# A change to a kernel

A Trainium2 kernel in Tile. Each change is traced through the code before it is run; then its result is given, and at the end why.

## The inputs

From the reference program:

~~~python
D_MODEL = 1024
BATCH = 1
SEQ = 2048
DEPTH = 1
DEC_BATCH = 8
DEC_SEQ = 16
PAST_LEN = 1024
CHUNK = 64
D_SSM = D_MODEL // 2
SSM_CH = 16
SSM_GROUPS = D_SSM // SSM_CH
SSM_STATE = 64
D_ATTN = D_MODEL - D_SSM
HEAD_DIM = 64
N_HEADS = D_ATTN // HEAD_DIM
PAST_CHUNKS = 8
BAND = PAST_CHUNKS + 1
REL_CLIP = 128
N_REL = 2 * REL_CLIP + 1
EPS = 1e-6
NEG_INF = -1e30
DT_MIN = 1e-3
DT_MAX = 1e-1
SPLITS = [D_SSM, 2 * D_SSM, 2 * D_SSM + D_ATTN, 2 * D_SSM + 2 * D_ATTN, 2 * D_SSM + 3 * D_ATTN]
D_IN = 2 * D_SSM + 4 * D_ATTN
kernel_name = "hymba_s5_chunkband_stream_step"
_drawn_inputs = setup_inputs
def setup_inputs(seed: int = 0) -> dict:
    key = jax.random.key(seed)
    ks = jax.random.split(key, 24)
    f32 = jnp.float32
    kv_rows = min(PAST_CHUNKS * CHUNK, PAST_LEN)
    nrm = lambda k, shp: jax.random.normal(k, shp, f32)
    a_im_base = math.pi * jnp.arange(SSM_STATE, dtype=f32)
    return {
        "x_prompt": nrm(ks[0], (BATCH, SEQ, D_MODEL)),
        "x_sample": nrm(ks[1], (DEC_BATCH, DEC_SEQ, D_MODEL)),
        "cache_k": nrm(ks[2], (DEPTH, DEC_BATCH, kv_rows, N_HEADS, HEAD_DIM)),
        "cache_v": nrm(ks[3], (DEPTH, DEC_BATCH, kv_rows, N_HEADS, HEAD_DIM)),
        "state_ssm_re": 0.1 * nrm(ks[4], (DEPTH, DEC_BATCH, SSM_GROUPS, SSM_STATE)),
        "state_ssm_im": 0.1 * nrm(ks[5], (DEPTH, DEC_BATCH, SSM_GROUPS, SSM_STATE)),
        "norm_gain": 1.0 + 0.05 * nrm(ks[6], (DEPTH, D_MODEL)),
        "w_in": nrm(ks[7], (DEPTH, D_MODEL, D_IN)) * D_MODEL ** -0.5,
        "ssm_a_re": -0.5 + 0.01 * nrm(ks[8], (DEPTH, SSM_GROUPS, SSM_STATE)),
        "ssm_a_im": a_im_base + 0.01 * nrm(ks[9], (DEPTH, SSM_GROUPS, SSM_STATE)),
        "ssm_b_re": nrm(ks[10], (DEPTH, SSM_GROUPS, SSM_STATE, SSM_CH)) * (2 * SSM_CH) ** -0.5,
        "ssm_b_im": nrm(ks[11], (DEPTH, SSM_GROUPS, SSM_STATE, SSM_CH)) * (2 * SSM_CH) ** -0.5,
        "ssm_c_re": nrm(ks[12], (DEPTH, SSM_GROUPS, SSM_CH, SSM_STATE)) * SSM_STATE ** -0.5,
        "ssm_c_im": nrm(ks[13], (DEPTH, SSM_GROUPS, SSM_CH, SSM_STATE)) * SSM_STATE ** -0.5,
        "ssm_d": nrm(ks[14], (DEPTH, SSM_GROUPS, SSM_CH)),
        "ssm_log_dt": jax.random.uniform(ks[15], (DEPTH, SSM_GROUPS), f32, math.log(DT_MIN), math.log(DT_MAX)),
        "w_glu": nrm(ks[16], (DEPTH, D_SSM, 2 * D_SSM)) * D_SSM ** -0.5,
        "q_norm_gain": 1.0 + 0.05 * nrm(ks[17], (DEPTH, HEAD_DIM)),
        "k_norm_gain": 1.0 + 0.05 * nrm(ks[18], (DEPTH, HEAD_DIM)),
        "rel_bias": 0.1 * nrm(ks[19], (DEPTH, N_HEADS, N_REL)),
        "w_out": nrm(ks[20], (DEPTH, D_MODEL, D_MODEL)) * D_MODEL ** -0.5,
    }
def setup_inputs(seed=0):
    import zlib
    import numpy as np
    out = dict(_drawn_inputs(seed))
    spreads = {}
    factors = {'ssm_a_re': 3.896,
     'ssm_c_re': 4.059,
     'ssm_c_im': 3.899,
     'q_norm_gain': 8.0,
     'rel_bias': 8.0}
    for name, (base, spread) in spreads.items():
        noise = np.random.default_rng([zlib.crc32(name.encode()), seed]).standard_normal(out[name].shape)
        drawn = base * np.exp(spread * noise) if base else spread * noise
        out[name] = __import__('jax').numpy.asarray(drawn.astype(out[name].dtype))
    for name, factor in factors.items():
        out[name] = (out[name] * factor).astype(out[name].dtype)
    return out
~~~

## The kernel

This version passes the check below. Parts that the changes do not touch are left out, as marked.

~~~python
import math
from contextlib import ExitStack
import concourse.bass as bass
import concourse.tile as tile
from concourse import mybir
F32 = mybir.dt.float32
F32R = mybir.dt.float32r
I32 = mybir.dt.int32
AF = mybir.ActivationFunctionType
OP = mybir.AluOpType
AX = mybir.AxisListType
PSUM = bass.MemoryType.PSUM
DRAM = bass.MemoryType.DRAM
NT = 17
TILES = [16] + list(range(16))
NG, CH, NS = 32, 16, 64
# ... lines 17 to 26 left out
def fv(ap):
    return ap.bitcast(F32)
def ap_of(t, offset, pat):
    return bass.AP(tensor=t.tensor, offset=t.offset + offset, ap=pat)
class Build:
# ... lines 32 to 35 left out
    def pool(self, st, name, bufs=1, side="left", space=None):
        kw = {"name": name, "bufs": bufs}
        if space is not None:
            kw["space"] = space
        if space is not DRAM:
            kw["side"] = side
        return st.enter_context(self.tc.tile_pool(**kw))
    def consts(self, st):
# ... lines 44 to 46 left out
        self.pst = self.pool(st, "pst", bufs=1, space=PSUM)
        d = self.pool(st, "dram", space=DRAM)
        self.u_d = d.tile([NT * 128, 512], F32, name="u_d")
        self.y_d = d.tile([NT * 128, 512], F32, name="y_d")
# ... lines 51 to 54 left out
        self.ga_d = d.tile([NT * 128, 512], F32, name="ga_d")
        self.gs_d = d.tile([NT * 128, 512], F32, name="gs_d")
        self.mt_d = d.tile([NT, 128, 8, 128], F32, name="mt_d")
# ... lines 58 to 71 left out
        self.ss = c.tile([128, NT], F32, name="ss")
        self.rstd = c.tile([128, NT], F32, name="rstd")
        self.hrstd = c.tile([128, NT], F32, name="hrstd")
# ... lines 75 to 86 left out
    def open_fg(self, st):
# ... lines 88 to 92 left out
        for ps in range(3):
            for gi in range(2):
                c = 512 * self.NAMES.index(self.PASSES[ps][gi])
                self.chunks += [((ps, gi, k), I["w_in"][128 * k:128 * k + 128, c:c + 512], k) for k in range(8)]
# ... lines 97 to 112 left out
    def conv_w(self):
# ... lines 114 to 117 left out
        raw = self.raws.pop(n)
        hi = self.wp.tile([128, 512], F32R, tag="whi", name="whi", bufs=16)
        lo = self.wp.tile([128, 512], F32R, tag="wlo", name="wlo", bufs=16)
        if k is None:
            nc.scalar.activation(out=hi, in_=raw, func=AF.Copy)
            nc.vector.tensor_sub(lo, raw, fv(hi))
        else:
            gcol = self.gain[:, k:k + 1]
            nc.scalar.activation(out=hi, in_=raw, func=AF.Copy, scale=gcol)
            nc.vector.scalar_tensor_tensor(lo, raw, gcol, fv(hi), op0=OP.mult, op1=OP.subtract)
        self.W[key] = (hi, lo)
# ... lines 129 to 131 left out
    def tick(self):
        self.step += 1
        while self.cq and self.step >= self.cq[0]:
            self.cq.pop(0)
            self.conv_w()
        while self.later and self.later[0][0] <= self.step:
            self.later.pop(0)[2]()
    def defer(self, n, fn):
        self.nd += 1
        self.later.append((self.step + n, self.nd, fn))
        self.later.sort(key=lambda e: e[:2])
# ... lines 143 to 148 left out
    def inproj(self):
# ... lines 150 to 155 left out
        seq = [(ps, t) for ps in range(3) for t in TILES]
# ... lines 157 to 161 left out
        def dma_h(i):
            if i >= len(seq):
                return
            ps, t = seq[i]
            raw = hp.tile([128, 8, 128], F32, tag="xraw", name="xraw", bufs=1)
            nc.sync.dma_start(raw, I["xT"][t])
            XR[i] = raw, load_tok(t) if ps == 0 else None
# ... lines 169 to 174 left out
        def conv_h(i):
            raw = XR[i][0]
            hi = hp.tile([128, 8, 128], F32R, tag="hhi", name="hhi")
            lo = hp.tile([128, 8, 128], F32R, tag="hlo", name="hlo")
            nc.scalar.activation(out=hi, in_=raw, func=AF.Copy)
            def rest():
                nc.vector.tensor_sub(lo, raw, fv(hi))
                xt = XR.pop(i)[1]
                if xt is not None:
                    sumsq(seq[i][1], xt)
                dma_h(i + 1)
            self.defer(2, rest)
            return hi, lo
        def rows(t):
            return slice(t * 128, (t + 1) * 128)
        def store(n, dst, src):
            self.defer(n, lambda: nc.sync.dma_start(dst, src))
        def ev_plain(g, t, z):
            r = self.rstd[:, t:t + 1]
            if g == "v" and t < 16:
                w = ev.tile([128, NH, 2, 64], F32R, tag="vhl", name="vhl", bufs=1)
                z3 = z.rearrange("p (h d) -> p h d", h=NH)
                nc.scalar.activation(out=w[:, :, 0], in_=z3, func=AF.Copy, scale=r)
                self.defer(1, lambda: nc.vector.scalar_tensor_tensor(w[:, :, 1], z3, r, fv(w[:, :, 0]), op0=OP.mult,
                                                                     op1=OP.subtract))
                store(4, self.vp_d[rows(t)], fv(w))
# ... lines 201 to 203 left out
            if g == "u":
                nc.scalar.activation(out=o, in_=z, func=AF.Copy, scale=r)
# ... lines 206 to 210 left out
                else:
                    store(3, self.vs_d, o)
                    store(3, self.O["vs"], o)
        def ev_norm(g, t, z):
            r = self.rstd[:, t:t + 1]
            zs = ev.tile([128, 512], F32, tag="zs", name="zs")
            sq = ev.tile([128, 512], F32, tag="sq", name="sq", bufs=1)
            s8 = ev.tile([128, 8], F32, tag="s8", name="s8")
            nc.scalar.activation(out=sq, in_=z, func=AF.Square, scale=r)
            nc.scalar.activation(out=zs, in_=z, func=AF.Copy, scale=r)
            z3 = zs.rearrange("p (h d) -> p h d", h=8)
            def power():
                nc.vector.tensor_reduce(s8, sq.rearrange("p (h d) -> p h d", h=8), axis=AX.X, op=OP.add)
                nc.gpsimd.tensor_scalar(s8, s8, 1.0 / 64, EPS, op0=OP.mult, op1=OP.add)
                nc.gpsimd.tensor_tensor(out=s8, in0=s8, in1=self.nhalf, op=OP.pow)
            def scale():
                nc.vector.tensor_mul(z3, z3, s8[:, :, None].to_broadcast([128, 8, 64]))
                if g == "k" and t >= 12:
                    o = ev.tile([128, 512], F32, tag="plain", name="plain")
                    nc.gpsimd.tensor_tensor(out=o.rearrange("p (h d) -> p h d", h=8), in0=z3,
                                            in1=self.kgrow[:, None, :].to_broadcast([128, 8, 64]), op=OP.mult)
                    store(4, self.O["kp"][(t - 12) * 128:(t - 11) * 128] if t < 16 else self.O["ks"], o)
            def turn():
                pt = self.pst.tile([128, 4, 128], F32, tag="tr", name="pt")
                for m in range(4):
                    nc.tensor.transpose(pt[:, m], zs[:, m * 128:(m + 1) * 128], self.ident)
                gcol = (self.kg2 if g == "k" else self.qg2)[:, 0:1]
                if t == 16:
                    o = ev.tile([128, 4, 128], F32, tag="kt", name="kt", bufs=1)
                    nc.scalar.activation(out=o, in_=pt, func=AF.Copy, scale=gcol)
                    store(2, self.ksd if g == "k" else self.qsd, o)
                    return
                hi = ev.tile([128, 4, 128], F32R, tag="kt", name="kth", bufs=1)
                lo = ev.tile([128, 4, 128], F32R, tag="ktl", name="ktl", bufs=1)
                nc.scalar.activation(out=hi, in_=pt, func=AF.Copy, scale=gcol)
                self.defer(2, lambda: nc.vector.scalar_tensor_tensor(lo, pt, gcol, fv(hi), op0=OP.mult,
                                                                     op1=OP.subtract))
                for x, o in enumerate((hi, lo)):
# ... lines 249 to 256 stand in the diff
            o = ev.tile([128, 512], F32, tag="plain", name="plain")
            h = self.hrstd[:, t:t + 1]
            nc.scalar.activation(out=th, in_=z, func=AF.Tanh, scale=h)
            nc.vector.tensor_scalar(xs, z, h, None, op0=OP.mult)
            self.defer(1, lambda: nc.vector.scalar_tensor_tensor(o, th, 1.0, xs, op0=OP.add, op1=OP.mult))
            def put():
                nc.sync.dma_start((self.ga_d if g == "ga" else self.gs_d)[rows(t)], o)
                self.flags[g, t] = True
            self.defer(4, put)
        EV = {"u": ev_plain, "v": ev_plain, "k": ev_norm, "q": ev_norm, "ga": ev_silu, "gs": ev_silu}
        x0 = ExitStack()
        p0 = self.pool(x0, "x0")
        raw = [p0.tile([128, 8, 128], F32, name=f"raw{j}") for j in range(2)]
        tok = [p0.tile([128, 1024], F32, name=f"tok{j}") for j in range(2)]
        H0 = [[hp.tile([128, 8, 128], F32R, tag=f"h{x}", name=f"h{x}") for x in ("hi", "lo")] for _ in range(2)]
        def quarter(j, q):
            c = slice(2 * q, 2 * q + 2)
            hi, lo = H0[j]
            nc.scalar.activation(out=hi[:, c], in_=raw[j][:, c], func=AF.Copy)
            nc.vector.tensor_sub(lo[:, c], raw[j][:, c], fv(hi[:, c]))
        n = 0
        for q in range(4):
            for j in range(2):
                nc.sync.dma_start(raw[j][:, 2 * q:2 * q + 2], I["xT"][TILES[j]][:, 2 * q:2 * q + 2])
                if n < self.NR:
                    self.load_w(n)
                    n += 1
        warm = self.pst.tile([128, 4, 128], F32, tag="tr", name="warm")
        for _ in range(self.WARM):
            nc.tensor.transpose(warm[:, 0], self.ident, self.ident)
        for q in range(4):
            for j in range(2):
                quarter(j, q)
                self.conv_w()
                if q == 0:
                    nc.sync.dma_start(tok[j], x3[TILES[j]])
        z0 = [self.psm.tile([128, 512], F32, tag="mm", name="z"),
              self.pst.tile([128, 4, 128], F32, tag="tr", name="z0").rearrange("p a b -> p (a b)")]
# ... lines 295 to 316 left out
        for ps in range(3):
            for ti, t in enumerate(TILES):
                if ps == 0 and ti < 2:
                    continue
                last = ti == NT - 1
                if last:
                    self.due(self.step + 4, 1.25, 16 if ps < 2 else 8)
                for gi in range(2):
                    g = passes[ps][gi]
                    z = self.psm.tile([128, 512], F32, tag="mm", name="z")
                    for k in range(8):
                        self.busy = bool(self.cq)
                        self.mm3(z, hs[0][:, k], hs[1][:, k], W[ps, gi, k], k == 0, k == 7)
                        if gi == 0 and k == 1:
                            if ps == 2 and last:
                                while not self.flags.get("y"):
                                    yield 500
                                self.glu_load(TILES[0])
                            else:
                                nxt = conv_h(ps * NT + ti + 1)
                        self.tick()
                        if ps == 2 and last and gi == 1 and k == 3:
# ... lines 339 to 343 left out
            if ps == 0:
                xst.close()
            if ps == 0:
                self.defer(2, lambda: self.flags.update(u=True))
    def exp_dve(self, pool, out, x, w):
# ... lines 349 to 358 left out
        ts(k, k, MAGIC, None, op0=OP.subtract)
# ... lines 360 to 372 left out
        stt(out, p, 1.0, fv(ki), op0=OP.add, op1=OP.mult)
        yield self.C_PREP
    def s5(self):
# ... lines 376 to 380 left out
        ps = self.pool(st, "s5ps", side="right", space=PSUM)
# ... lines 382 to 406 left out
        pst = ExitStack()
        pp = self.pool(pst, "s5p", side="right")
# ... lines 409 to 438 left out
        lh = fv(lhr)
        ll, a, ra, e, th, tl = tiny("ll"), tiny("a"), tiny("ra"), tiny("e"), tiny("th"), tiny("tl")
        tt(ll, li, lh, op=OP.subtract)
        ts(a, lh, ch, None, op0=OP.mult)
        ts(ra, a, MAGIC, MAGIC, op0=OP.add, op1=OP.subtract)
        yield self.C_PREP
        tt(a, a, ra, op=OP.subtract)
# ... lines 446 to 452 left out
        ts(th, th, MAGIC12, MAGIC12, op0=OP.add, op1=OP.subtract)
        tt(tl, a, th, op=OP.subtract)
# ... lines 455 to 458 left out
        for lo, n, base, step in ((0, 9, 0, 1), (9, 16, 8, 8), (25, 16, 0, 128)):
            nc.gpsimd.iota(NV[:, lo:lo + n], pattern=[[step, n]], base=base, channel_multiplier=0,
# ... lines 461 to 468 left out
        ts(r, f, MAGIC, MAGIC, op0=OP.add, op1=OP.subtract)
        yield 500
        tt(f, f, r, op=OP.subtract)
# ... lines 472 to 476 left out
        for out, sft in ((g, 0.0), (f, 0.25)):
# ... lines 478 to 480 left out
            ts(r, f, MAGIC, MAGIC, op0=OP.add, op1=OP.subtract)
            yield 500
            tt(r, f, r, op=OP.subtract)
# ... lines 484 to 486 left out
            nc.scalar.activation(out=out, in_=r, func=AF.Sin, scale=2.0 * math.pi)
# ... lines 488 to 508 left out
        ts(nr, ArD[:, :, 1], 1.0, None, op0=OP.subtract)
# ... lines 510 to 523 left out
        tt(fi, fi, t0, op=OP.subtract)
# ... lines 525 to 540 left out
        tt(Xs, Xs, T1, op=OP.subtract)
# ... lines 542 to 552 left out
        tt(AH0s, AH0s, T2, op=OP.subtract)
        yield 500
        pst.close()
        while not self.flags.get("u"):
# ... lines 557 to 559 left out
        for i in range(2):
            t = cp2 = mp.tile([128, GB, 128], F32, name=f"T{i}", bufs=1)
            nc.gpsimd.memset(t, 0.0)
            Tm.append(t)
# ... lines 564 to 566 left out
        def build_a(b):
# ... lines 568 to 573 left out
            tt(ca, ca, tmp, op=OP.subtract)
# ... lines 575 to 583 left out
        def build_b(b):
            gs = slice(b * GB, (b + 1) * GB)
            pv = ps.tile([128, GB, 128], F32, tag="ut", name="pv")
# ... lines 587 to 589 left out
            nc.scalar.activation(out=vb, in_=pv, func=AF.Copy)
            VB[b] = vb
        def build_c(b):
            pk = ps.tile([16, GB, 128], F32, tag="ut", name="pk")
# ... lines 594 to 602 left out
        def build_e(b):
            kr = KR.pop(b)
# ... lines 605 to 609 left out
        U, P, UT, HP = {}, {}, {}, {}
# ... lines 611 to 615 left out
        def perm_u(b, i):
            n = BLK[i][1]
            u = U.pop((b, i))
            o = mp.tile([128, GB, L, CH], F32, tag="P", name="P")
            src = u[0:n].rearrange("p j (g h) -> p g j h", g=GB)
            nc.scalar.activation(out=o[0:n], in_=src, func=AF.Copy)
            P[b, i] = o.rearrange("p g j h -> p g (j h)")
        def step_a(b, i):
# ... lines 624 to 630 left out
            p = ps.tile([128, GB, 128], F32, tag="ut", name="ut")
            o = P.pop((b, i))
            for g in range(GB):
                nc.tensor.transpose(p[:, g, 0:n], o[0:n, g], self.ident[0:n, 0:n])
            nc.scalar.activation(out=UT[b][:, :, c0:c0 + n], in_=p[:, :, 0:n], func=AF.Copy)
# ... lines 636 to 644 left out
        def tables(q):
# ... lines 646 to 655 left out
            gtt(out=co, in0=co, in1=tmp, op=OP.subtract)
# ... lines 657 to 664 left out
        def step_b1(b, g):
            v = ps.tile([128, 272], F32, tag="v", name="v", bufs=2)
            nc.tensor.matmul(v, VB[b][:, g], UT[b][:, g], start=True, stop=True)
            VV[b, g] = v
        def step_swap(b, g):
            v = VV[b, g]
            vs = mp.tile([128, 272], F32, tag="vs", name="vs")
            nc.scalar.activation(out=vs[0:64], in_=v[64:128], func=AF.Copy)
            nc.scalar.activation(out=vs[64:128], in_=v[0:64], func=AF.Copy)
            VV[b, g] = v, vs
        def step_rot(b, g):
            q = b * GB + g
            v, vs = VV.pop((b, g))
            co, si = TB.pop(q)
# ... lines 679 to 694 left out
        def step_gs(b, g):
            G, co, si = GG[b, g]
            Gs = mp.tile([128, 256], F32, tag="Gs", name="Gs", bufs=1)
            nc.scalar.activation(out=Gs[0:64], in_=G[64:128], func=AF.Copy)
            nc.scalar.activation(out=Gs[64:128], in_=G[0:64], func=AF.Copy)
            GG[b, g] = G, Gs, co, si
        def step_h(b, g):
            q = b * GB + g
            G, Gs, co, si = GG.pop((b, g))
# ... lines 704 to 707 left out
            tt(HP[b][:, g, 1:257], t3, t4, op=OP.subtract)
            nc.vector.tensor_copy(FINp[:, q:q + 1], HP[b][:, g, 256:257])
        def step_c(b, i):
            c0, n = BLK[i]
            p = ps.tile([128, GB, 128], F32, tag="y", name="y", bufs=2)
# ... lines 713 to 721 left out
        def step_y(b, i):
            c0, n = BLK[i]
            y = YS.pop((b, i))
            nc.sync.dma_start(y4[c0:c0 + n, :, b * GB * CH:(b + 1) * GB * CH], y[0:n])
        SL = self.SL_S5
# ... lines 727 to 729 left out
        for q in range(2):
            for _ in tables(q):
                yield 2 * SL
        perm_u(0, 0)
        build_b(0)
        yield SL
        for n in range(3):
            if n == 1:
                build_d(0)
            feed(n)
            if n == 0:
                build_c(0)
            if n == 2:
                build_e(0)
            yield SL
        for b in range(NBATCH):
            nx = b + 1 < NBATCH
            for sl in range(6):
                if 2 <= sl:
                    step_gs(b, sl - 2)
                if sl < 4:
                    step_b1(b, sl)
                    step_swap(b, sl)
                if 1 <= sl < 5:
                    step_rot(b, sl - 1)
                if b and 1 <= sl < 4:
                    step_y(b - 1, sl - 1)
                yield SL
                if 2 <= sl:
                    step_h(b, sl - 2)
                q = b * GB + sl
                tg = tables(q + 2) if sl < 4 and q + 2 < NG else iter(())
                next(tg, None)
                if b and sl < 3:
                    step_c(b - 1, sl)
                if nx:
                    if sl == 0:
                        build_a(b + 1)
                    if sl == 3:
                        build_b(b + 1)
                        yield SL
                    if sl == 4:
# ... lines 772 to 777 stand in the diff
                        build_e(b + 1)
                yield SL
                for _ in tg:
                    pass
        for i in range(3):
            step_c(NBATCH - 1, i)
            yield 1740
            step_y(NBATCH - 1, i)
        pf = ps.tile([32, 128], F32, tag="ut", name="pf")
        nc.tensor.transpose(pf, FINp, self.ident)
        of = mp.tile([32, 128], F32, tag="bt", name="of", bufs=1)
        nc.vector.tensor_copy(of, pf)
# ... lines 790 to 802 stand in the diff
        nc, I = self.nc, self.I
        self.st_line = ExitStack()
        c = self.pool(self.st_line, "line", side="right")
        self.rl = c.tile([NH, 768], F32, name="rl")
        self.rr = c.tile([NH, 257], F32, name="rr")
        nc.gpsimd.dma_start(self.rr, I["rel"])
    def bias_rows(self):
        nc, rl, rr = self.nc, self.rl, self.rr
        nc.vector.tensor_scalar(self.qg2, self.qg2, -0.125, None, op0=OP.mult)
        nc.vector.tensor_scalar(rl[:, 511:768], rr, -1.0, None, op0=OP.mult)
        nc.vector.tensor_scalar(rl[:, 0:511], rr[:, 0:1].to_broadcast([NH, 511]), -1.0, None, op0=OP.mult)
        nc.gpsimd.dma_start(self.rl_d, rl)
        self.st_line.close()
        yield 600
        for h in range(NH):
            nc.gpsimd.dma_start(self.tl_d[h], ap_of(self.rl_d, 768 * h, [[0, 128], [1, 767]]))
            yield 1000
    def decode(self):
        nc, I = self.nc, self.I
        st = ExitStack()
        p = self.pool(st, "dec", side="right", bufs=2)
        ps = self.pool(st, "decps", side="right", space=PSUM)
        Dn = p.tile([128, 528], F32, name="Dn", bufs=1)
        nc.sync.dma_start(Dn, ap_of(self.tl_d, 127, [[128 * 767, NH], [766, 16], [1, 528]]))
        kts = p.tile([128, 4, 128], F32, name="kts", bufs=1)
        nc.sync.dma_start(kts, self.ksd)
        qbd = p.tile([128, 4, NB, 32], F32, name="qbd", bufs=1)
        nc.gpsimd.memset(qbd, 0.0)
        for s in range(2):
            r = slice(64 * s, 64 * s + 64)
            nc.sync.dma_start(qbd[r, :, :, 16 * s:16 * s + 16].rearrange("p m b i -> p (m b) i"),
                              self.qsd[r].rearrange("p m (b i) -> p (m b) i", b=NB))
        m0 = p.tile([128, 1], F32, name="m0", bufs=1)
        m1 = p.tile([128, 1], F32, name="m1", bufs=1)
        nc.vector.tensor_reduce(m0, self.ident.rearrange("p (m s i) -> p s m i", m=4, s=2)[:, 0], axis=AX.XY, op=OP.add)
        nc.vector.tensor_scalar(m1, m0, -1.0, 1.0, op0=OP.mult, op1=OP.add)
        KV, SM, PT = {}, {}, {}
        KC = {}
# ... lines 841 to 853 left out
        def qk(b):
            kc = KC.pop(b)
            s = ps.tile([128, 2, 512], F32, tag="s", name="s")
# ... lines 857 to 866 left out
            nc.vector.tensor_tensor_reduce(out=sn.rearrange("p (a k) -> p a k", a=2), in0=s[:, :, 0:264],
                                           in1=Dn.rearrange("p (a k) -> p a k", a=2), scale=1.0, scalar=3e38,
                                           op0=OP.add, op1=OP.min, accum_out=mn[:, 0:1])
            SM[b] = sn, mn
        def soft(b):
            sn, mn = SM[b]
            pr = p.tile([128, 528], F32, tag="pr", name="pr")
            nc.scalar.activation(out=pr, in_=sn, func=AF.Exp, scale=-1.0, bias=mn[:, 0:1], accum_out=mn[:, 1:2])
            nc.vector.reciprocal(out=mn[:, 1:2], in_=mn[:, 1:2])
            nc.vector.tensor_mul(mn[:, 2:3], mn[:, 1:2], m0)
            nc.vector.tensor_mul(mn[:, 3:4], mn[:, 1:2], m1)
            SM[b] = pr, mn
        def tr(b):
            pr, mn = SM[b]
            t = ps.tile([128, 8, 128], F32, tag="pt", name="pt")
            for k in range(4):
                nc.tensor.transpose(t[:, k], pr[:, 128 * k:128 * k + 128], self.ident)
            nc.tensor.transpose(t[0:16, 4], pr[:, 512:528], self.ident)
            o = p.tile([128, 5, 128], F32, tag="pts", name="pts")
            nc.scalar.activation(out=o[:, 0:4], in_=t[:, 0:4], func=AF.Copy)
            nc.vector.tensor_copy(o[0:16, 4], t[0:16, 4])
            PT[b] = o
        def pv(b):
            vc, vn, ga = KV.pop(b)
            t = PT.pop(b)
            pr, mn = SM.pop(b)
            o = ps.tile([128, 128], F32, tag="o", name="o")
            for m in range(4):
                r = slice(32 * m, 32 * m + 32)
                c = slice(128 * m, 128 * m + 128)
                tp = (0, 32 * m)
                for k in range(4):
                    nc.tensor.matmul(o[r], t[:, k, r], vc[:, k, c], start=(k == 0), stop=False, tile_position=tp)
                nc.tensor.matmul(o[r], t[0:16, 4, r], vn[0:16, c], start=False, stop=True, tile_position=tp)
            od = p.tile([128, 64], F32, tag="od", name="od")
            nc.vector.tensor_scalar(od, o[:, 0:64], mn[:, 2:3], None, op0=OP.mult)
            nc.vector.scalar_tensor_tensor(od, o[:, 64:128], mn[:, 3:4], od, op0=OP.mult, op1=OP.add)
            nc.vector.tensor_mul(od, od, ga)
# ... lines 905 to 911 stand in the diff
                load_k(i + 2)
                yield 1100
            if 0 <= i - 1 < NB:
                soft(i - 1)
            if 0 <= i - 2 < NB:
                tr(i - 2)
                yield 550
            if 0 <= i - 3 < NB:
                pv(i - 3)
                yield 1400
            if 0 <= i - 1 < NB:
                load_v(i - 1)
        mt = p.tile([128, 512], F32, tag="mt", name="mt", bufs=1)
        nc.sync.dma_start(mt, self.ms_d)
        yield 7000
        t = ps.tile([128, 8, 128], F32, tag="pt", name="pt")
        for k in range(4):
            nc.tensor.transpose(t[:, k], mt[:, 128 * k:128 * k + 128], self.ident)
        o = p.tile([128, 5, 128], F32, tag="pts", name="pts")
        nc.scalar.activation(out=o[:, 0:4], in_=t[:, 0:4], func=AF.Copy)
        nc.sync.dma_start(self.mt_d[16, :, 4:8, :], o[:, 0:4])
        yield 430
        st.close()
    def attention(self):
        nc, I = self.nc, self.I
        st = ExitStack()
        p = self.pool(st, "att", side="right", bufs=2)
        ps = self.pool(st, "attps", side="right", space=PSUM)
        NP = 8
        sub = nc.gpsimd.tensor_tensor
        KS, Q, VB, BI, GA = {}, {}, {}, {}, {}
        S, PR, PT, SUM, OT, GT = {}, {}, {}, {}, {}, {}
        starts = [sum(self.GROUPS[:i]) for i in range(len(self.GROUPS))]
        base = [max(0, b - 2) for b in starts]
        width = max(b + n - o for b, n, o in zip(starts, self.GROUPS, base)) * 256
        grp = {P: g for g, b in enumerate(starts) for P in range(b, b + self.GROUPS[g])}
        units = [(m, P) for g, b in enumerate(starts) for m in range(4) for P in range(b, b + self.GROUPS[g])]
        jobs, need = [], []
        for m, P in units:
            g = grp[P]
            first = P == starts[g]
            for B in range(base[g] if first else P, P + 1):
                jobs.append((m, g, B, (m, P) if B == P else None))
            need.append(len(jobs))
# ... lines 956 to 961 left out
        def load(n):
# ... lines 963 to 969 left out
            for x in range(2):
                nc.sync.dma_start(fv(KS[g, m][64 * x:64 * x + 64, :, off:off + 256]), rows(self.kt_d, x))
            if u is not None:
                Q[u] = []
                for x in range(2):
                    q = p.tile([128, 2, 256], F32R, tag=f"q{x}", name=f"q{x}", bufs=3)
                    for c in range(2):
                        nc.sync.dma_start(fv(q[64 * c:64 * c + 64]), rows(self.qt_d, x))
                    Q[u].append(q)
            v = p.tile([128, 2, 2, 128], F32R, tag="vhl", name="vhl", bufs=7)
            nc.sync.dma_start(fv(v), self.vp_d[cols, 2 * m:2 * m + 2].rearrange("(t p) s x d -> p t s (x d)", p=128))
            VB[g, m, B] = v
        def load_ga(u):
            m, P = u
            ga = p.tile([128, 2, 128], F32, tag="ga", name="ga", bufs=3)
            nc.sync.dma_start(ga, self.ga_d[256 * P:256 * P + 256, 128 * m:128 * m + 128]
                              .rearrange("(t p) e -> p t e", p=128))
            GA[u] = ga
        def span(i):
            return max(0, i - 4), i + 1
        def qk(x):
            m, P, s, a = x
            i = 2 * P + a
            k0, k1 = span(i)
            n = (k1 - k0) * 128
            parts = [(0, n)] if n <= 512 else [(0, 320), (320, 320)]
            ps_s = ps.tile([128, 2, 512], F32, tag="s", name="s")
            ks = KS[grp[P], m][:, s]
            key = 128 * k0 - 256 * base[grp[P]]
            for bank, (c0, w) in enumerate(parts):
                for j, qq in enumerate(Q[m, P]):
                    nc.tensor.matmul(ps_s[:, bank, 0:w], qq[:, s, 128 * a:128 * a + 128],
                                     ks[:, key + c0:key + c0 + w], start=(j == 0), stop=(j == 1))
            sn = p.tile([128, 640], F32, tag="sn", name="sn", bufs=3)
            mn = p.tile([128, 1], F32, tag="mn", name="mn")
            b = BI[2 * m + s][:, 640 - n:640]
            if len(parts) == 2:
                o, i0, i1 = (sn.rearrange("p (a k) -> p a k", a=2), ps_s[:, :, 0:320],
                             b.rearrange("p (a k) -> p a k", a=2))
            else:
                o, i0, i1 = sn[:, 0:n], ps_s[:, 0, 0:n], b
            nc.vector.tensor_tensor_reduce(out=o, in0=i0, in1=i1, scale=1.0, scalar=3e38, op0=OP.add, op1=OP.min,
                                           accum_out=mn)
            S[x] = sn, mn, n
        def soft(x):
            m, P, s, a = x
            sn, mn, n = S.pop(x)
            if (m, P) not in SUM:
                SUM[m, P] = p.tile([128, 2, 2], F32, tag="sum", name="sum", bufs=3)
# ... lines 1019 to 1025 stand in the diff
            t = ps.tile([128, 8, 128], F32, tag="pt", name="pt")
            for k in range(k1 - k0):
                nc.tensor.transpose(t[:, k], pr[:, 128 * k:128 * k + 128], self.ident)
            if a == 0:
                PT[m, P, s] = (p.tile([128, 6, 2, 128], F32R, tag="pth", name="pth"),
                               p.tile([128, 6, 2, 128], F32R, tag="ptl", name="ptl"))
            j = k0 - (2 * P - 4)
            n = k1 - k0
# ... lines 1034 to 1039 stand in the diff
            w0 = 2 * P - 4
            kts = [2 * P] + [k for k in range(max(0, w0), 2 * P + 2) if k != 2 * P]
            hl = PT.pop(x)
            for n, k in enumerate(kts):
                a0, a1 = (0, 1) if k == w0 else ((1, 2) if k == 2 * P + 1 else (0, 2))
                w = VB[grp[P], m, k // 2][:, k % 2, s, :]
                for j, t in enumerate(hl):
                    nc.tensor.matmul(o[:, a0:a1], w, t[:, k - w0, a0:a1, :], start=(n == 0 and j == 0),
                                     stop=(n == len(kts) - 1 and j == 1), skip_group_check=True)
            if s == 0:
                OT[m, P] = p.tile([128, 2, 128], F32, tag="ot", name="ot")
            mine, other = ((slice(0, 64), slice(64, 128)), (slice(64, 128), slice(0, 64)))[s]
            tmp = p.tile([128, 2, 128], F32, tag="tmp", name="tmp", bufs=1)
            nc.scalar.activation(out=tmp[mine], in_=o[other], func=AF.Copy)
            ot = OT[m, P]
            post.append(lambda: nc.vector.tensor_tensor(out=ot[mine], in0=o[mine], in1=tmp[mine], op=OP.add))
        def gate_a(u):
            sm = SUM.pop(u)
            g = GA.pop(u)
            nc.vector.reciprocal(out=sm, in_=sm)
# ... lines 1060 to 1085 stand in the diff
        while nj < need[0]:
# ... lines 1087 to 1093 stand in the diff
            if i < N:
                x = subs[i]
                ui = i // 4
                m, P = units[ui]
                while not self.flags.get(("ga", 2 * P + 1)):
                    yield None
# ... lines 1100 to 1107 stand in the diff
                soft(x)
            if i >= 2 and i - 2 < N and subs[i - 2][3] == 1:
# ... lines 1110 to 1122 stand in the diff
                if lastu and r in (0, 2) and nb < len(heads):
                    bias(heads[nb])
                    nb += 1
                if r == 1 and ui + 1 < len(units):
                    load_ga(units[ui + 1])
                if ui + 1 < len(units):
# ... lines 1129 to 1134 stand in the diff
        y = self.ev.tile([128, 512], F32, tag="zs", name="y")
        self.nc.sync.dma_start(y, self.y_d[128 * t:128 * t + 128])
        self.GY[t] = y
    def glu_tr(self, t):
        nc = self.nc
        y = self.GY.pop(t)
        pt = self.pst.tile([128, 4, 128], F32, tag="tr", name="ty")
        for k in range(4):
            nc.tensor.transpose(pt[:, k], y[:, 128 * k:128 * k + 128], self.ident)
# ... lines 1144 to 1150 stand in the diff
        W, Z = self.W, {}
        def out(t):
            ms = Z.pop(t)
            pt = self.pst.tile([128, 4, 128], F32, tag="tr", name="tm")
# ... lines 1155 to 1162 stand in the diff
            if i == NT - 1:
                self.due(self.step + 2, 1.25, 8)
            if i == NT - 2:
                self.out_load(0)
            hi, lo = self.GY.pop(t)
            g = self.ev.tile([128, 512], F32, tag="plain", name="gs")
            nc.sync.dma_start(g, self.gs_d[128 * t:128 * t + 128])
            z = {}
            for f in (1, 0):
                z[f] = self.psm.tile([128, 512], F32, tag="mm", name="z")
                for k in range(4):
                    self.busy = i == NT - 1
                    self.mm3(z[f], hi[:, k], lo[:, k], W[3, f, k], k == 0, k == 3)
                    self.tick()
                    yield 650
                    if f == 1 and k == 1:
                        if i + 1 < NT:
                            self.glu_tr(TILES[i + 1])
                            yield 430
                        else:
                            self.out_conv(0)
                        if i + 2 < NT:
                            self.glu_load(TILES[i + 2])
                    if f == 0 and k == 1 and i:
                        out(TILES[i - 1])
                        yield 430
                if f == 1:
                    th = self.ev.tile([128, 512], F32, tag="sq", name="th", bufs=1)
# ... lines 1191 to 1197 stand in the diff
    def out_load(self, i):
        m = self.hp.tile([128, 8, 128], F32, tag="xraw", name="mt", bufs=1)
        self.nc.sync.dma_start(m, self.mt_d[TILES[i]])
        self.OM[i] = m
    def out_conv(self, i):
        m = self.OM.pop(i)
# ... lines 1204 to 1210 stand in the diff
        x3 = I["x"].rearrange("(t p) d -> t p d", p=128)
        M, H = self.OM, self.OH
        load, conv = self.out_load, self.out_conv
        def ready(i):
            return i < NT and (TILES[i] == 16 or ("att", TILES[i] // 2) in self.flags)
        def ahead(i):
            if i + 1 not in H and i + 1 in M:
                conv(i + 1)
                def more():
                    if ready(i + 2):
                        load(i + 2)
                self.defer(3, more)
            elif i + 1 not in H and ready(i + 1):
                load(i + 1)
        for i, t in enumerate(TILES):
            while i not in H:
                if i in M:
                    conv(i)
                    while self.later:
                        self.later.pop(0)[2]()
                elif ready(i):
                    load(i)
                else:
                    yield 500
            hi, lo = H.pop(i)
            for f in range(2):
                c = slice(512 * f, 512 * f + 512)
                x = self.ev.tile([128, 512], F32, tag="zs", name="x")
                nc.sync.dma_start(x, x3[t][:, c])
                z = self.psm.tile([128, 512], F32, tag="mm", name="z")
                for k in range(8):
                    self.busy = bool(self.cq)
                    self.mm3(z, hi[:, k], lo[:, k], self.W[4, f, k], k == 0, k == 7)
                    self.tick()
                    if k in (1, 5):
                        ahead(i)
                    yield 650
                o = self.ev.tile([128, 512], F32, tag="plain", name="o")
                nc.vector.tensor_tensor(out=o, in0=z, in1=x, op=OP.add)
                dst = O["yp"][128 * t:128 * t + 128, c] if t < 16 else O["ys"][:, c]
                nc.sync.dma_start(dst, o)
    R_PREP, R_S5, R_DEC = 0.2, 0.42, 0.9
# ... lines 1253 to 1258 stand in the diff
    def background(self):
        yield 3000
        yield from self.bias_rows()
        yield from self.s5()
        while not self.flags.get(("ga", 16)):
            yield None
        yield from self.decode()
        self.flags["dec"] = True
        yield from self.attention()
    def foreground(self):
        yield from self.inproj()
        yield from self.glu()
        yield from self.outproj()
    def ratio(self):
        if self.busy:
            return 0.0
        if not self.flags.get("u"):
            return self.R_PREP
        if not self.flags.get("y"):
            return self.R_S5
        if not self.flags.get("dec"):
            return self.R_DEC
        left = 1224 - 16 * 2 * self.GROUPS[-1] - self.MARGIN - self.step
        return min(2.0, max(0.5, self.att_left * 2.625 * self.SL_ATT / (650.0 * max(left, 1))))
    busy = False
    def run(self):
        with ExitStack() as st:
            self.GY, self.OM, self.OH = {}, {}, {}
            self.consts(st)
            self.open_fg(st)
            self.late_consts()
            bg = self.background()
            alive = True
            credit = 0.0
            for cst in self.foreground():
                credit += cst * self.ratio()
                while alive and credit > 0:
                    try:
# ... lines 1297 to 1300 left out
                    if w is None:
# ... lines 1302 to 1306 left out
def layout(inp):
# ... lines 1308 to 1318 left out
    a = {
        "x": x,
        "xT": x.reshape(NT, 128, 8, 128).transpose(0, 3, 2, 1),
# ... lines 1322 to 1336 left out
OUTS = {
    "yp": (2048, 1024), "ys": (128, 1024),
    "kp": (512, 512), "vp": (512, 512), "rp": (32, 64), "ip": (32, 64),
    "ks": (128, 512), "vs": (128, 512), "rs": (256, 64), "is": (256, 64),
# ... lines 1341 to 1358 left out
~~~

## The check

Each version is built for the chip and then run in the instruction-level simulator with its race detector on. The run must end, and the outputs must be finite and agree with the reference within bounds. A version can fail by a data race, a semaphore race, a deadlock, NaN or inf, wrong values, a read of memory that it has not written, or a refusal by the build. The simulator fills memory that was never written with NaN and refuses most reads of bytes that still belong to an earlier tile. Tile gives a tile its slot at its first write; tiles of one tag take their slots in the order in which the code first writes them, while other ready work may be reordered; a deadlock over slots is found when the kernel is built.

## Change 1, to the kernel above

~~~diff
--- before.py
+++ after.py
@@ -249,8 +249,8 @@
                     dst = (self.kt_d if g == "k" else self.qt_d)[x].rearrange("(m p) t -> p m t", p=128)
                     store(2 + 3 * x, dst[:, :, t * 128:(t + 1) * 128], fv(o))
             self.defer(2, power)
-            self.defer(7, scale)
-            self.defer(11, turn)
+            self.defer(self.T_SCALE, scale)
+            self.defer(self.T_TURN, turn)
         def ev_silu(g, t, z):
             th = ev.tile([128, 512], F32, tag="zs", name="th")
             xs = ev.tile([128, 512], F32, tag="sq", name="xs", bufs=1)
@@ -772,6 +772,7 @@
                         build_c(b + 1)
                         yield SL
                         build_d(b + 1)
+                        yield SL
                     if sl >= 3:
                         feed(3 * (b + 1) + sl - 3)
                     if sl == 5:
@@ -790,13 +791,14 @@
         nc.sync.dma_start(self.O["rp"], of[:, 0:64])
         nc.sync.dma_start(self.O["ip"], of[:, 64:128])
         for i in range(2):
+            yield 1500
             pf = ps.tile([128, 128], F32, tag="ut", name="pf2")
             nc.tensor.transpose(pf, FINs[:, 4 * i:4 * i + 4].rearrange("p b g -> p (b g)"), self.ident)
             of = mp.tile([128, 128], F32, tag="bt", name="of2", bufs=1)
             nc.vector.tensor_copy(of, pf)
             nc.sync.dma_start(self.O["rs"][128 * i:128 * i + 128], of[:, 0:64])
             nc.sync.dma_start(self.O["is"][128 * i:128 * i + 128], of[:, 64:128])
-        yield 300
+        yield 1500
         self.flags["y"] = True
         st.close()
     def bias_line(self):
@@ -905,7 +907,7 @@
             nc.sync.dma_start(ap_of(self.ms_d, 16 * b * 512, [[64, NH], [512, 16], [1, 64]]), od)
         load_k(0)
         load_k(1)
-        yield 9000
+        yield 12000
         for i in range(NB + 3):
             if i < NB:
                 qk(i)
@@ -1019,7 +1021,7 @@
             nc.scalar.activation(out=sn[:, 0:n], in_=sn[:, 0:n], func=AF.Exp, scale=-1.0, bias=mn,
                                  accum_out=SUM[m, P][:, a, s:s + 1])
             PR[x] = sn
-        def tr(x):
+        def tr(x, gate):
             m, P, s, a = x
             k0, k1 = span(2 * P + a)
             pr = PR.pop(x)
@@ -1034,6 +1036,8 @@
             h, l = (v[:, j:j + n, a, :] for v in PT[m, P, s])
             nc.scalar.activation(out=h, in_=t[:, 0:n], func=AF.Copy)
             post.append(lambda: nc.vector.tensor_tensor(out=l, in0=t[:, 0:n], in1=fv(h), op=OP.subtract))
+            if gate is not None:
+                gate_b(gate, t[:, 6:8])
         def pv(x):
             m, P, s = x
             o = ps.tile([128, 2, 128], F32, tag="o", name="o")
@@ -1060,26 +1064,28 @@
             g4 = g.rearrange("p t (s d) -> p t s d", s=2)
             nc.gpsimd.tensor_tensor(out=g4, in0=g4, in1=sm[:, :, :, None].to_broadcast([128, 2, 2, 64]), op=OP.mult)
             GT[u] = g
-        def gate_b(u):
+        def gate_b(u, t):
             m, P = u
             g = GT.pop(u)
-            t = self.pst.tile([128, 2, 128], F32, tag="tr", name="tg")
             for a in range(2):
                 nc.tensor.transpose(t[:, a], g[:, a], self.ident)
             o = p.tile([128, 2, 128], F32, tag="mo", name="mo")
-            nc.vector.tensor_mul(o, OT.pop(u), t)
+            ot = OT.pop(u)
             def put():
                 nc.sync.dma_start(self.mt_d[2 * P:2 * P + 2, :, 4 + m, :].rearrange("t p q -> p t q"), o)
                 if m == 3:
                     self.flags["att", P] = True
-            post.append(put)
+            post.append(lambda: nc.vector.tensor_mul(o, ot, t))
+            late.append(put)
         subs = [(m, P, s, a) for m, P in units for s in range(2) for a in range(2)]
         SL = self.SL_ATT
         heads = [2 * m + s for g in range(len(starts)) for m in range(4) for s in range(2)]
         bias(heads[0])
         bias(heads[1])
-        post = []
+        post, late = [], []
         def flush():
+            while late:
+                late.pop(0)()
             while post:
                 post.pop(0)()
         nb, nj = 2, 0
@@ -1087,7 +1093,7 @@
             load(nj)
             nj += 1
         load_ga(units[0])
-        yield 12 * SL
+        yield 16 * SL
         N = len(subs)
         for i in range(N + 8):
             self.att_left = N + 8 - i
@@ -1100,8 +1106,10 @@
                 qk(x)
                 yield SL
                 flush()
+            gate = units[(i - 7) // 4] if i >= 7 and (i - 7) % 4 == 0 and (i - 7) // 4 < len(units) else None
             if 0 <= i - 1 < N:
-                tr(subs[i - 1])
+                tr(subs[i - 1], gate)
+                gate = None
                 yield SL
                 flush()
             if i < N:
@@ -1110,13 +1118,12 @@
                 pv(subs[i - 2][:3])
                 yield SL
                 flush()
+            if gate is not None:
+                gate_b(gate, ps.tile([128, 8, 128], F32, tag="pt", name="pt")[:, 6:8])
+                yield SL
+                flush()
             if i >= 4 and (i - 4) % 4 == 0 and (i - 4) // 4 < len(units):
                 gate_a(units[(i - 4) // 4])
-            if i >= 7 and (i - 7) % 4 == 0 and (i - 7) // 4 < len(units):
-                u = units[(i - 7) // 4]
-                gate_b(u)
-                yield SL // 2
-                flush()
             if i < N:
                 r = i % 4
                 lastu = P == starts[grp[P]] + self.GROUPS[grp[P]] - 1
@@ -1129,6 +1136,8 @@
                     while nj < need[ui + 1] and need[ui + 1] - nj > 1 - r:
                         load(nj)
                         nj += 1
+        yield SL
+        flush()
         self.flags["att"] = True
         st.close()
     def glu_load(self, t):
@@ -1144,7 +1153,7 @@
         hi = self.hp.tile([128, 8, 128], F32R, tag="hhi", name="yh")
         lo = self.hp.tile([128, 8, 128], F32R, tag="hlo", name="yl")
         nc.scalar.activation(out=hi[:, 0:4], in_=pt, func=AF.Copy)
-        nc.vector.tensor_tensor(out=lo[:, 0:4], in0=pt, in1=fv(hi[:, 0:4]), op=OP.subtract)
+        self.defer(1, lambda: nc.vector.tensor_tensor(out=lo[:, 0:4], in0=pt, in1=fv(hi[:, 0:4]), op=OP.subtract))
         self.GY[t] = hi, lo
     def glu(self):
         nc = self.nc
@@ -1155,8 +1164,8 @@
             for k in range(4):
                 nc.tensor.transpose(pt[:, k], ms[:, 128 * k:128 * k + 128], self.ident)
             o = self.ev.tile([128, 4, 128], F32, tag="kt", name="mo", bufs=1)
-            nc.scalar.activation(out=o, in_=pt, func=AF.Copy)
-            nc.sync.dma_start(self.mt_d[t, :, 0:4, :], o)
+            nc.scalar.activation(out=o, in_=pt, func=AF.Copy, scale=0.5)
+            self.defer(2, lambda: nc.sync.dma_start(self.mt_d[t, :, 0:4, :], o))
         for i, t in enumerate(TILES):
             if i == 0:
                 self.due(self.step + 16, 10, 8)
@@ -1191,7 +1200,7 @@
                     nc.scalar.activation(out=th, in_=z[1], func=AF.Tanh, scale=0.5)
             ms = self.ev.tile([128, 512], F32, tag="ktl", name="ms", bufs=1)
             nc.vector.scalar_tensor_tensor(ms, th, 1.0, z[0], op0=OP.add, op1=OP.mult)
-            nc.vector.scalar_tensor_tensor(ms, ms, 0.5, g, op0=OP.mult, op1=OP.mult)
+            self.defer(1, lambda ms=ms, g=g: nc.gpsimd.tensor_tensor(out=ms, in0=ms, in1=g, op=OP.mult))
             Z[t] = ms
         yield 500
         out(TILES[-1])
@@ -1204,7 +1213,7 @@
         hi = self.hp.tile([128, 8, 128], F32R, tag="hhi", name="mh")
         lo = self.hp.tile([128, 8, 128], F32R, tag="hlo", name="ml")
         self.nc.scalar.activation(out=hi, in_=m, func=AF.Copy)
-        self.defer(2, lambda: self.nc.vector.tensor_sub(lo, m, fv(hi)))
+        self.defer(2, lambda: self.nc.gpsimd.tensor_tensor(out=lo, in0=m, in1=fv(hi), op=OP.subtract))
         self.OH[i] = hi, lo
     def outproj(self):
         nc, I, O = self.nc, self.I, self.O
@@ -1253,6 +1262,7 @@
     MARGIN = 4
     att_left = 136
     C_PREP = 400
+    T_SCALE, T_TURN = 8, 14
     WARM = 24
     SL_S5, SL_ATT = 800, 660
     GROUPS = [4, 2, 2]
~~~

### Trace

1. The hunks, in order.
- `ev_norm`: `scale` is deferred 8 ticks (was 7) and `turn` 14 (was 11); tags "zs", "sq", "s8", "tr", "kt".
- `s5`: one added yield, and 300 becomes 1500. `decode`: 9000 becomes 12000. All are pacing.
- Attention `tr` takes `gate` and calls `gate_b(gate, t[:, 6:8])` on the "pt" PSUM tile.
- `gate_b` loses its "tr" tile; the multiply goes to `post`, the DMA `put` to a new list `late`; tag "mo", `mt_d`, flag ("att", P).
- `flush` empties `late` first, then `post`.
- Loop: the gate moves into `tr`, with a fallback "pt" tile at the tail and a final flush.
- `glu_tr`: the write of `lo[:, 0:4]` is deferred one tick.
- `out`: scale 0.5 on the copy, DMA to `mt_d` deferred two ticks.
- `glu`: the multiply of `ms` by `g` moves to GpSimd, deferred one tick.
- `out_conv`: the subtract moves to GpSimd, writing float32r `lo`.

2. Is the multiply into "mo" traced before the DMA that reads it? `gate_b` runs these two lines in one call:
`post.append(lambda: nc.vector.tensor_mul(o, ot, t))`
`late.append(put)`
Neither is emitted yet. The caller then runs `yield SL` and `flush()`. No flush comes between the two appends, so both entries meet in the same flush.

3. `flush` reads `while late: late.pop(0)()` and only afterwards `while post: post.pop(0)()`. Run by hand for the first gate: i = 7, (7−7) % 4 = 0, gate = units[0] = (0, 0). `tr(subs[6], gate)` appends the subtract for `l` to `post`; `gate_b` emits two transposes, allocates `o`, appends the multiply and `put`. The flush then emits, in order: `dma_start(self.mt_d[0:2, :, 4, :]..., o)`, the subtract, the multiply. The DMA is traced first.

4. Who writes `o` before that DMA? `o = p.tile([128, 2, 128], F32, tag="mo", name="mo")` is new in this call, and its only writer is the multiply. Dependencies follow trace order, so the DMA has no producer to wait on, and the multiply becomes a write-after-read that waits for the DMA. On unit 0 no earlier "mo" tile exists; the 1024 bytes a partition are unwritten or belong to a tile of a closed pool on the right side. The removed code had `nc.vector.tensor_mul(o, OT.pop(u), t)` inline with `put` in `post`, which supplied the order now lost.

5. Middle and last trips. There are 32 units (8 values of P, 4 of m), N = 128, matching `att_left = 136` = N + 8. Gates fall at i = 7, 11, …, 131. At i = 71 (unit 16) the sequence is that of step 3; with bufs=2 the bytes of a "mo" slot still belong to an earlier tile. At i = 127, i−1 = 126 < 128, so `tr` carries unit 30. At i = 131, `tr` is skipped and the fallback `gate_b` handles unit 31; its flush again emits `put` before the multiply. The final `flush()` finds both lists empty, which indicates the intended one-flush lag never occurs. All 32 stores read `o` before its write.

6. Can this end in the build and not in the run? Tile gives a slot at the first write, and here the first traced access is a read. The printed lines show no builder check for that, and the Trainium skill does not say. On the printed lines the access is a read of unwritten memory.

7. PSUM use of `t[:, 6:8]`. `t` is [128, 8, 128] fp32, 4096 bytes a partition, two banks. `span` gives at most 5 blocks, indices 0 to 4. Slices 6 and 7 are bytes 3072 to 4095, in the second bank, shared with slice 4. The Trainium skill, page "PSUM — Partial Sum Buffer", makes an access by two engines at once to the same bank and quadrant an error. All these accesses are in one tile, where Tile serializes same-bank pairs across engines, so where n is 5 the gate transposes wait for the ScalarE copy of `t[:, 0:n]`. The transposes clear bits, not data, so slice 4 survives for the deferred subtract. The multiply has one PSUM input, `t`, with `ot` in SBUF: legal.

8. Operands of the gate at i = 7. `GT[units[0]]` is set by `gate_a` at i = 4. `OT` halves come from `pv` at i = 3 (subs[1]) and i = 5 (subs[3]), each flushed at once. Both are complete before the multiply.

9. `glu_tr` deferral. Called after the tick at f = 1, k = 1; `lo` is written at the tick of k = 2. `out` takes "tr" at f = 0, k = 1, four ticks after the call, and the next tile reads `lo` later still. The call for tile 0 lies in left-out lines, as does the body of `mm3`, so whether `lo[:, 0]` is read before the first tick for that tile cannot be settled.

10. `ms` deferral. For i < 16 the multiply is emitted at the first tick of the next tile, and `out(TILES[i - 1])` follows six ticks in. For the last tile the lines are `Z[t] = ms`, `yield 500`, `out(TILES[-1])`, with no `tick` between. The transposes would read `ms` without the factor `g`, giving finite wrong values in `mt_d[15]`. This lies after the whole GLU phase.

11. `out` DMA deferred two ticks: "kt" (bufs=1) is next written eight ticks later, or for the last `out` two ticks later, after that DMA is emitted. For tile 16, `out` runs at i = 1 and `out_load(0)` at i = 15, so that load follows its store. For tile 15 the store lands two ticks into `outproj`, far ahead of `load(16)`. The 0.5 commutes with the transpose. `ms`, `g`, `lo`, `m`, `hi` are all SBUF, so GpSimd touches no PSUM; on a float32r output from GpSimd the Trainium skill does not say.

12. `T_TURN` = 14. The emission lines of the evacuations are left out; groups are 8 ticks apart. A `zs` first written at tick T is last read at T+14, and the "zs" tile two allocations on is written at T+16 at the earliest. `scale` at T+8 precedes `turn`. "kt" is stored at T+16 and "ktl" at T+19, before the next `turn`, at T+22 at the earliest. "tr" is released at T+16. With two buffers this holds by two ticks; the pool's bufs value is not printed.

13. Weighing. The read of "mo" before its write (steps 3 to 5) is fixed by trace order, holds on every schedule, and first arises at i = 7 of attention. The missing gate on tile 15 (step 10) gives only wrong values at the final comparison. A build refusal (steps 6, 11) is possible but unsupported by printed lines. The forecast is a failure at the first `put` DMA, reading unwritten or stale "mo" bytes.

Verdict before the run: it reads memory that it has not written, or goes out of bounds (chance of passing: 2 in 100).

### Result

The version read memory that it had not written, or went out of bounds.

~~~text
RuntimeError: Attempt to read data for sbuf tensor mo_7682 (id: 1412) accessed memory that's potentially conflicting with
  - mt_7249 (line 926, 
~~~

## Why change 1 failed

Another version passed the same check. Against the failing version:

~~~diff
--- before.py
+++ after.py
@@ -1028,6 +1028,8 @@
             t = ps.tile([128, 8, 128], F32, tag="pt", name="pt")
             for k in range(k1 - k0):
                 nc.tensor.transpose(t[:, k], pr[:, 128 * k:128 * k + 128], self.ident)
+            if gate is not None:
+                gate_b(gate, t[:, 6:8])
             if a == 0:
                 PT[m, P, s] = (p.tile([128, 6, 2, 128], F32R, tag="pth", name="pth"),
                                p.tile([128, 6, 2, 128], F32R, tag="ptl", name="ptl"))
@@ -1036,8 +1038,6 @@
             h, l = (v[:, j:j + n, a, :] for v in PT[m, P, s])
             nc.scalar.activation(out=h, in_=t[:, 0:n], func=AF.Copy)
             post.append(lambda: nc.vector.tensor_tensor(out=l, in0=t[:, 0:n], in1=fv(h), op=OP.subtract))
-            if gate is not None:
-                gate_b(gate, t[:, 6:8])
         def pv(x):
             m, P, s = x
             o = ps.tile([128, 2, 128], F32, tag="o", name="o")
@@ -1075,8 +1075,10 @@
                 nc.sync.dma_start(self.mt_d[2 * P:2 * P + 2, :, 4 + m, :].rearrange("t p q -> p t q"), o)
                 if m == 3:
                     self.flags["att", P] = True
-            post.append(lambda: nc.vector.tensor_mul(o, ot, t))
-            late.append(put)
+            def mul():
+                nc.vector.tensor_mul(o, ot, t)
+                late.append(put)
+            post.append(mul)
         subs = [(m, P, s, a) for m, P in units for s in range(2) for a in range(2)]
         SL = self.SL_ATT
         heads = [2 * m + s for g in range(len(starts)) for m in range(4) for s in range(2)]
@@ -1136,7 +1138,6 @@
                     while nj < need[ui + 1] and need[ui + 1] - nj > 1 - r:
                         load(nj)
                         nj += 1
-        yield SL
         flush()
         self.flags["att"] = True
         st.close()
@@ -1200,8 +1201,10 @@
                     nc.scalar.activation(out=th, in_=z[1], func=AF.Tanh, scale=0.5)
             ms = self.ev.tile([128, 512], F32, tag="ktl", name="ms", bufs=1)
             nc.vector.scalar_tensor_tensor(ms, th, 1.0, z[0], op0=OP.add, op1=OP.mult)
-            self.defer(1, lambda ms=ms, g=g: nc.gpsimd.tensor_tensor(out=ms, in0=ms, in1=g, op=OP.mult))
             Z[t] = ms
+            if i + 1 < NT:
+                self.defer(1, lambda ms=ms, g=g: nc.gpsimd.tensor_tensor(out=ms, in0=ms, in1=g, op=OP.mult))
+        nc.vector.tensor_tensor(out=ms, in0=ms, in1=g, op=OP.mult)
         yield 500
         out(TILES[-1])
     def out_load(self, i):
~~~

The message reports a read of `mo_7682` whose bytes still belong to `mt_7249`. The line number it gives points to the `mt` tile of `decode`, whose right-side pool closed before "att" opened. The message does not name the reader; by the printed code it is the DMA in `put`, the only reader of `o`.

`gate_b` queues `post.append(lambda: nc.vector.tensor_mul(o, ot, t))` and `late.append(put)` in one call, and `flush` empties `late` before `post`. At the first gate, i = 7, the next flush traces `dma_start(self.mt_d[...], o)` before the multiply, the only writer of `o`. The deciding rule comes from the code: Tile orders accesses as they are traced, so this read has no producer to wait on. The kernel before the change wrote `o` inline and queued only `put`.

In the repair, `late.append(put)` moves inside `mul`, after the multiply. `mul` runs in the `post` loop, when `late` is already drained, so `put` is traced one flush later. The bare `flush()` after the loop emits the last one. This cures the order.

A chip would be harmed too (not run). The multiply waits for the DMA as a write after a read, so stale SBUF bytes go to `mt_d[..., 4 + m, :]` and on into `outproj`.

The trace in hindsight. Steps 3 and 4 decided it: `put` traced before the multiply, on bytes of a closed right-side pool. Step 1 miscounts: `s5` gains two yields, not one (`yield SL` after `build_d(b + 1)` and `yield 1500` at the head of the `pf2` loop); both are pacing and do not bear on the fault. Recounted: 32 units, N = 128, gates at i = 7 to 131, slices 6 and 7 at bytes 3072 to 4095.

The message comes from the run, so neither build refusal of steps 6 and 11 occurred. The second fault, step 10, is absent from the passing version, which multiplies the last `ms` inline; its effect in the failing version is not run. Steps 9 and 12 rested on left-out lines and an unprinted `bufs`; the passing version keeps those lines, which settles them in the simulator only.

To carry over. When a write and the DMA that stores it are moved into separate deferred lists, run the flush by hand and check that the write is traced first. Also check that the last entry is drained after the loop.
